# A change to a kernel

A Trainium2 kernel in Tile. Each change is traced through the code before it is run; then its result is given, and at the end why.

## The inputs

From the reference program:

~~~python
D_MODEL = 1024
BATCH = 1
SEQ = 2048
DEPTH = 1
D_MIX = 2 * D_MODEL
A_HEADS = 16
A_HEAD_DIM = 64
A_WIDTH = A_HEADS * A_HEAD_DIM
A_ROT_DIM = A_HEAD_DIM // 4
DILATED_PATTERNS = ((128, 1), (512, 4), (2048, 16))
MLA_HEADS = 8
MLA_Q_RANK = 256
MLA_KV_RANK = 128
MLA_NOPE_DIM = 64
MLA_ROPE_DIM = 32
MLA_V_DIM = 64
MLA_WIDTH = MLA_HEADS * MLA_V_DIM
N_MEM = 256
MEM_HEADS = 4
MEM_HEAD_DIM = 128
MEM_WIDTH = MEM_HEADS * MEM_HEAD_DIM
ROPE_THETA = 500000.0
Q_BLOCK = 128
NORM_EPS = 1e-5
NEG_INF = -1e30
DEEPNORM_ALPHA = (2 * DEPTH) ** 0.25
DEEPNORM_BETA = (8 * DEPTH) ** -0.25
IN_SPLITS = (A_WIDTH, A_WIDTH, A_WIDTH, A_WIDTH,
             MLA_Q_RANK, MLA_KV_RANK, MLA_ROPE_DIM, MLA_WIDTH,
             MEM_WIDTH, MEM_WIDTH)
D_IN = sum(IN_SPLITS)
kernel_name = "hymba_dilated_mla_memory_deepnorm"
_first_inputs = setup_inputs
_narrow_inputs = setup_inputs
~~~

The reference program's inputs, by name, type and shape:

~~~text
x: float32 [1, 2048, 1024]
mem: float32 [1, 256, 1024]
positions: int32 [1, 2048]
g_emb: float32 [1024]
b_emb: float32 [1024]
w_in: float32 [1, 1024, 6048]
g_cq: float32 [1, 256]
g_ckv: float32 [1, 128]
w_uq: float32 [1, 256, 768]
w_ukv: float32 [1, 128, 1024]
w_mem_kv: float32 [1, 1024, 1024]
g_out_a: float32 [1, 1024]
g_out_b: float32 [1, 512]
g_out_m: float32 [1, 512]
w_out: float32 [1, 2048, 1024]
g_post: float32 [1, 1024]
b_post: float32 [1, 1024]
~~~

## The kernel

This version passes the check below. Parts that the changes do not touch are left out, as marked.

~~~python
import math
from collections import deque
from contextlib import ExitStack
import concourse.bass as bass
import concourse.tile as tile
from concourse import mybir
from concourse.masks import make_identity
from concourse._compat import with_exitstack
F32 = mybir.dt.float32
F32R = mybir.dt.float32r
F16 = mybir.dt.float16
BF16 = mybir.dt.bfloat16
# ... lines 13 to 18 left out
S, D, P = 2048, 1024, 128
NT, NCH, NQ = S // P, D // P, S // 512
AH, AE = 16, 64
BH = 8
MH = 4
# ... lines 24 to 29 left out
B_QA, B_KA, B_G, B_V, B_MQ, B_C = 0, 8, 16, 32, 40, 44
# ... lines 31 to 37 left out
def two_pi_parts():
    import numpy as np
    parts, rest = [], 2.0 * math.pi
    for bits in (8, 8, 8):
# ... lines 42 to 44 left out
        parts.append(v)
        rest -= v
    parts.append(float(np.float32(rest)))
    return parts
@with_exitstack
def tile_layer(ctx: ExitStack, tc: tile.TileContext, x, mem, pos, invf, sgn, g_embT, b_embT, g_emb, b_emb, w_in,
               g_cqT, g_ckvT, w_uq, w_ukv, w_mkv, g_outT, w_out, g_post, b_post, out):
    nc = tc.nc
    dram = ctx.enter_context(tc.tile_pool(name="dram", bufs=1, space=DRAM))
    cpool = ctx.enter_context(tc.tile_pool(name="const", bufs=1))
    banks = {}
    def psum(stack, **kinds):
        for kind, (bufs, width) in kinds.items():
            pool = stack.enter_context(tc.tile_pool(name="ps_" + kind, bufs=bufs, space=PSUM, reuse_waits="tile"))
            banks[kind] = (pool, width)
    def bank(kind, dt=F32):
        pool, width = banks[kind]
        return pool.tile([P, (512 if dt == F32 else 1024) * width], dt, tag=kind, name="ps_" + kind)
    def ps_mm():
        return bank("mm")
    def ps_x(dt=F32):
        return bank("x", dt)
    def ps_o():
        return bank("o")
    def in_order(*more):
        return tc.manual_schedule(engines={mybir.EngineType.PE, *more})
    EALL = mybir.EngineType.SP, mybir.EngineType.Activation, mybir.EngineType.DVE, mybir.EngineType.Pool
    def scratch(name, shape, dt=F32):
        return dram.tile(shape, dt, name=name)
    qh_n = scratch("qh_n", [AH, AE, S], F16)
    q_r = scratch("q_r", [AH, 2 * AE, S], F16)
    k_n = scratch("k_n", [AH, 2 * AE, S + WRAP], F16)
    kh_r = scratch("kh_r", [AH, AE, S], F16)
    mraw = scratch("mraw", [AH, 48, P])
    mneg = scratch("mneg", [AH * 8, 256], F16)
    ascale_d = scratch("ascale_d", [P, AH])
    va_d = scratch("va_d", [AH // 2, S + WRAP, 258], F16)
# ... lines 82 to 97 left out
    vb_d = scratch("vb_d", [BH // 2, S, 258], F16)
    un_b = scratch("un_b", [1, BH * 64], BF16)
    ob_d = scratch("ob_d", [S, BH * 64])
    om_d = scratch("om_d", [S, MH * P])
    h_d = scratch("h_d", [S, D])
    mkv_d = scratch("mkv_d", [2 * MH, P, 2, 256])
# ... lines 104 to 107 left out
    ident_h = cpool.tile([P, P], F16, name="ident_h")
# ... lines 109 to 115 left out
    def rsqrt(pool, dst, var, tag, bufs=2, meanwhile=None):
# ... lines 117 to 119 left out
        if meanwhile is not None:
# ... lines 121 to 141 left out
    def mm3(ps, chunks, between=None):
        n = 3 * len(chunks)
        i = 0
        for sh, sl, mh, ml in chunks:
            if between is not None:
# ... lines 147 to 151 left out
    def step():
        if fill:
            f = fill.popleft()
            if f is not None:
# ... lines 156 to 176 left out
    def split_weights(pool, src, n, tag="w", raws=1, raw=None):
        if raw is None:
            raw = pool.tile([P, n], F32, tag=tag + "r", bufs=raws, name="w_raw")
        if src is not None:
            nc.sync.dma_start(out=raw, in_=src)
        wh = pool.tile([P, n], F32, tag=tag + "h", name="w_h")
        nc.scalar.copy(R(wh[:]), raw)
        wl = pool.tile([P, n], F32, tag=tag + "l", name="w_l")
        nc.gpsimd.tensor_tensor(out=R(wl[:]), in0=raw, in1=wh, op=ALU.subtract)
        return wh, wl
    def value_block(vpool, chunks, vnat, unscale, dst, w, vt_bufs=1, both=False):
        amax = vpool.tile([P, NQ], F32, tag="vmx", name="v_amax")
        vt = vpool.tile([P, S], F32, tag="vt", bufs=vt_bufs, name="v_t")
        for n in range(NQ):
            ps = chunks(n)
            nc.scalar.activation(vt[:, n * 512:(n + 1) * 512], ps, AF.Copy, scale=w.un)
# ... lines 193 to 202 left out
        vh = vpool.tile([P, S], F16, tag="vh", bufs=1, name="v_h")
        vl = vpool.tile([P, S], F16, tag="vl", bufs=1, name="v_l")
# ... lines 205 to 209 left out
        def turn(half, src, o):
            def go():
                pt = ps_x(F16)
# ... lines 213 to 218 left out
                else:
                    nc.scalar.copy(vo, pv)
                if half == 1 and o and dst is not None:
                    dst_t = dst.rearrange("(t p) c -> p t c", p=P)
                    nc.sync.dma_start(out=dst_t[:, 0:NT], in_=vnat[:].rearrange("p t h c -> p t (h c)"))
                    nc.sync.dma_start(out=dst_t[:, NT:], in_=vnat[:, 0:WRAP // P].rearrange("p t h c -> p t (h c)"))
            return go
        return [turn(half, src, o) for half in range(2) for src, o in ((vh, 0), (vl, 65))]
    early = ExitStack()
# ... lines 228 to 234 stand in the diff
        hc = [st.enter_context(tc.tile_pool(name=f"hT{n}", bufs=1)).tile([P, 2, NCH, 512], F16, name=f"hT{n}") for n, st in enumerate(hpools)]
        hh, hl = [t[:, 0] for t in hc], [t[:, 1] for t in hc]
        def row(pool, src, n, name, dt=F32):
            t = pool.tile([P, n], dt, bufs=1, name=name)
            nc.sync.dma_start(out=t, in_=AP(src, 0, [[0, P], [1, n]]))
# ... lines 240 to 243 left out
        def root_power(dst, src):
            y = wpool.tile([P, 1], F32, tag="rp", name="rp")
            nc.vector.tensor_scalar(out=y.bitcast(I32), in0=src.bitcast(I32), scalar1=-0.5, scalar2=float(0x5F3759DF + (14 << 23)),
                                    op0=ALU.mult, op1=ALU.add)
            nc.vector.tensor_scalar(out=dst.bitcast(I32), in0=y.bitcast(I32), scalar1=0x7F800000, scalar2=None, op0=ALU.bitwise_and)
        class Block:
            def __init__(self, b, aside=False):
                self.b, self.aside = b, aside
# ... lines 252 to 266 stand in the diff
                nc.tensor.matmul(ps[:, 8:9], ones_f, self.fro, start=True, stop=True, skip_group_check=True)
                self.ws = wpool.tile([P, 1], F32, tag="ws", name="ws")
# ... lines 269 to 275 stand in the diff
                nc.scalar.activation(self.wh, self.raw, AF.Copy, scale=self.ws)
            def low(self):
                if not self.aside:
                    nc.vector.scalar_tensor_tensor(out=self.wl, in0=self.raw, scalar=self.ws, in1=self.wh, op0=ALU.mult, op1=ALU.subtract)
                    return
                nc.scalar.activation(self.raw, self.raw, AF.Copy, scale=self.ws)
                nc.gpsimd.tensor_tensor(out=self.wl, in0=self.raw, in1=self.wh, op=ALU.subtract)
            def split(self):
                if self.fro is None:
                    self.square()
                if self.un is None:
                    self.scale()
                self.high()
                self.low()
                return self
            def parts(self, c):
                f = slice(c * P, (c + 1) * P)
                return self.wh[:, f], self.wl[:, f]
# ... lines 294 to 297 left out
        def meanwhile(n, *blocks):
            for f in (Block.load, Block.square, Block.split)[n:n + 1]:
# ... lines 300 to 308 left out
        def token_bound(gT, bT):
            t = nz.tile([P, 4], F32, bufs=1, name="tb")
            row1 = nz.tile([1, P + 1], F32, bufs=1, name="tb_row")
            one = nz.tile([P, P], F32, bufs=1, name="tb_one")
            nc.vector.memset(one, 1.0)
            j = nz.tile([P, NCH], F32, bufs=1, name="tb_j")
            nc.vector.tensor_reduce(out=t[:, 0:1], in_=gT, axis=AX.X, op=ALU.max, apply_absolute_value=True)
            nc.scalar.activation(j, bT, AF.Square, accum_out=t[:, 1:2])
# ... lines 317 to 321 left out
            nc.tensor.matmul(ps2[:, 1:2], one, t[:, 1:2], start=True, stop=True, skip_group_check=True)
            nc.scalar.activation(t[:, 2:3], ps2[:, 0:1], AF.Square)
            nc.vector.scalar_tensor_tensor(out=t[:, 3:4], in0=t[:, 2:3], scalar=float(D), in1=ps2[:, 1:2], op0=ALU.mult, op1=ALU.add)
            nc.vector.tensor_scalar(out=hbound, in0=t[:, 3:4], scalar1=2.0, scalar2=None, op0=ALU.mult)
            root_power(hs[:, 0:1], hbound[:])
# ... lines 327 to 338 stand in the diff
            for c in range(NCH):
                nc.tensor.matmul(ps[:, 0:1], sq[:, c * P:(c + 1) * P], ones_b, start=(c == 0), stop=(c == NCH - 1))
            if block is not None:
                block.scale(ps)
            t = nz.tile([P, 1], F32, tag="wsum", bufs=2, name="w_sum")
            nc.vector.tensor_copy(t, ps[:, 0:1])
            return t
# ... lines 346 to 349 left out
        def norm_of(raw, norm, block=None):
            head_sums(column_sums(squares(raw, block), block), norm)
        def power_of(i, a, b):
            n, p = norms[:, i, a:b], powers[:, i, a:b]
            if a == 0:
                t = nz.tile([P, 1], F32, tag="wpair", bufs=2, name="w_pair")
# ... lines 356 to 364 left out
        def query_scales():
            power_of(1, 0, 8)
            t = nz.tile([P, 8], F32, bufs=1, name="qs_t")
            m = nz.tile([P, 2], F32, bufs=1, name="qs_m")
# ... lines 369 to 372 left out
            pick = nz.tile([P, AH], F32, bufs=1, name="pick")
# ... lines 374 to 377 left out
            mb = nz.tile([P, P], F32, bufs=1, name="qs_mb")
# ... lines 379 to 381 left out
            af = nz.tile([P, AH], F32, bufs=1, name="qs_af")
            nc.vector.tensor_scalar(out=af, in0=ps[:, 0:AH], scalar1=AE ** -0.5 * 2.0 ** -24, scalar2=None, op0=ALU.mult)
            nc.sync.dma_start(out=ascale_d, in_=af)
        def to_r(t):
            return t.rearrange("p (j r) -> p r j", r=16)
# ... lines 387 to 392 stand in the diff
                if un is not None:
                    self.fold(un)
            def fold(self, un):
                scale = sk.tile([P, 1], F32, tag="st_sc", bufs=4, name="st_sc")
                nc.vector.tensor_tensor(out=scale, in0=self.scale, in1=un, op=ALU.mult)
                self.scale = scale[:]
            def rows(self, d, half=0):
                r0 = 64 * half + 8 * self.d8
                return d[:, r0:r0 + 8, :]
            def take(self, src, n):
                c = slice(n * 512, (n + 1) * 512)
                hi = sk.tile([P, 512], F16, tag="st_h", name="st_h")
                nc.scalar.activation(hi, src, AF.Copy, scale=self.scale)
                nc.sync.dma_start(out=self.rows(qh_n if self.is_q else k_n)[:, :, c], in_=hi)
                if not self.is_q:
                    lo = sk.tile([P, 512], F16, tag="st_l", name="st_l")
# ... lines 409 to 415 stand in the diff
                else:
                    nc.vector.scalar_tensor_tensor(out=lo, in0=src, scalar=self.scale, in1=hi, op0=ALU.mult, op1=ALU.subtract)
                    nc.sync.dma_start(out=self.rows(k_n, 1)[:, :, c], in_=lo)
                    if n == 0:
                        nc.sync.dma_start(out=self.rows(k_n)[:, :, S:S + WRAP], in_=hi[:, 0:WRAP])
                        nc.sync.dma_start(out=self.rows(k_n, 1)[:, :, S:S + WRAP], in_=lo[:, 0:WRAP])
                if n == NQ - 1:
                    nc.sync.dma_start(out=self.rows(q_r, 1) if self.is_q else self.rows(kh_r), in_=self.hr)
                    if self.is_q:
                        nc.sync.dma_start(out=self.rows(q_r), in_=self.lr)
        def tables():
            with tc.tile_pool(name="tg", bufs=1, reuse_waits="tile", side="right") as p0:
# ... lines 428 to 457 left out
        def query_norms(*blocks):
            for d8 in blocks:
                raw = sk.tile([P, D], F32, tag="wq", bufs=1, name="w_raw")
                nc.sync.dma_start(out=raw, in_=w_in[B_QA + d8])
                norm_of(raw, norms[:, 1, d8:d8 + 1])
        def plain(is_q, blocks):
            for d8 in blocks:
                w = Block((B_QA if is_q else B_KA) + d8).load()
                if not is_q:
                    norm_of(w.raw, norms[:, 0, d8:d8 + 1], w)
# ... lines 468 to 474 stand in the diff
        def rotary(is_q):
            base = B_QA if is_q else B_KA
            wa, wb = (Block(base + i).load() for i in range(2))
            for i, w in enumerate((wa, wb)):
                if not is_q:
# ... lines 480 to 483 left out
            sa, sb = Sink(is_q, 0), Sink(is_q, 1)
            for n in range(NQ):
                tb = []
                for which in range(2):
                    t = ro.tile([P, 512], F32, tag=f"trg{which}", name="trg")
                    nc.sync.dma_start(out=t, in_=AP(trig_d[which], n * 512, [[0, 16], [S, 8], [1, 512]]))
                    tb.append(t)
# ... lines 491 to 493 left out
                if is_q and n == 1:
                    values0.append(Block(B_V).split())
                for first, u1, other, u2, op, sink in ((pa, wa.un, pb, wb.un, ALU.subtract, sa), (pb, wb.un, pa, wa.un, ALU.add, sb)):
# ... lines 497 to 503 left out
        def embed(p0):
            gT, bT = (p0.tile([P, NCH], F32, name=z) for z in ("gT", "bT"))
            xs, mvs, pts, two, sums, csum = {}, {}, {}, [], {}, {}
            def load(t):
                xs[t] = p0.tile([P, D], F32, tag="xt", bufs=6, name="xt")
                nc.sync.dma_start(out=xs[t], in_=x[t * P:(t + 1) * P, :])
            def spread(t):
                if t % 2 == 0:
                    mvs[t // 2] = p0.tile([P, 2, 2], F32, tag="mv", bufs=2, name="mv")
                layer_stats(p0, xs[t], mvs[t // 2][:, t % 2, :])
            def roots(t, n, meanwhile=None):
                ts, mv = slice(t, t + n), mvs[t // 2][:, t % 2:t % 2 + n, :]
                nc.vector.tensor_copy(stats[:, 0, ts], mv[:, :, 0])
                rsqrt(p0, stats[:, 1, ts], mv[:, :, 1], "rs", 2, meanwhile)
# ... lines 518 to 529 left out
            def split(i):
                g, n, half, c = place(i)
                hf, pt = p0.tile([P, 2, 256], F32, tag="hf", bufs=2, name="hf"), pts.pop(i)
                for k in range(2):
                    nc.scalar.activation(hf[:, k, :], pt[:, 256 * k:256 * k + 256], AF.Identity, bias=bT[:, c + k:c + k + 1],
                                         scale=gT[:, c + k:c + k + 1])
                nc.scalar.copy(hh[n][:, c:c + 2, half], hf)
                nc.gpsimd.tensor_tensor(out=hl[n][:, c:c + 2, half], in0=hf, in1=hh[n][:, c:c + 2, half], op=ALU.subtract)
# ... lines 538 to 544 stand in the diff
                        nc.tensor.matmul(sums[b][:, half], w, h[n][:, k, half], start=(i % 8 == 0 and k == 0 and j == 0),
                                         stop=(i % 8 == 7 and k == c + 1 and j == 2), skip_group_check=True)
                if i % 8 == 7:
                    sinks[b].take(sums[b][:], n)
            for t, src in ((gT, g_embT), (bT, b_embT)):
                nc.sync.dma_start(out=t, in_=src)
            load(0)
            load(1)
            two.append(Block(B_KA + 2).load())
# ... lines 554 to 570 stand in the diff
                g, k = i // 4 + 1, i % 4
                if g < 8:
                    if k == 0:
                        spread(2 * g)
                    if k == 1:
                        spread(2 * g + 1)
                if i < 32:
                    split(i)
                if g < 8:
                    if k == 1:
                        roots(2 * g, 2)
                    if k == 2:
                        normalise(2 * g)
# ... lines 584 to 604 stand in the diff
            powers = nz.tile([P, 2, 8], F32, bufs=1, name="powers")
            kscale = nz.tile([P, 8], F32, bufs=1, name="kscale")
            qscale = nz.tile([P, 8], F32, bufs=1, name="qscale")
            hbound = nz.tile([P, 1], F32, bufs=1, name="hbound")
            ones_b = nz.tile([P, 1], BF16, bufs=1, name="ones_b")
            same_head = nz.tile([P, P], F32, bufs=1, name="same_head")
            with tc.tile_pool(name="p0", bufs=1, side="right") as p0, in_order(*EALL):
# ... lines 612 to 618 stand in the diff
                with tc.tile_pool(name="sl", bufs=2, reuse_waits="tile", side="right") as sl:
                    plain(True, range(2, 8))
                    rotary(True)
        def gate_chunk(g, w, n, between):
            ps = project(w, n, between)
            sg = gz.tile([P, 512], F32, tag="sg", name="sg")
            nc.scalar.activation(sg, ps, AF.Silu, scale=w.un)
            (nc.gpsimd if 0 < g < 10 else nc.vector).tensor_scalar(out=sg, in0=sg, scalar1=gO[:, g:g + 1], scalar2=None, op0=ALU.mult)
            nc.sync.dma_start(out=gate_d[g * P:(g + 1) * P, n * 512:(n + 1) * 512], in_=sg)
        def gate_block(g, between, w, *after):
            after = [Block(b, g < 10) for b in after]
# ... lines 630 to 633 left out
        with tc.tile_pool(name="va", bufs=2, reuse_waits="tile", side="right") as va, in_order(*EALL):
            ws = [*values0, Block(B_V + 1).load(), *(Block(B_V + b) for b in range(2, 8)), *(Block(B_G + g) for g in range(2))]
            va.tile([P, S], F32, tag="vt", bufs=1, name="v_t")
            vn = [va.tile([P, NT, 2, 129], F16, bufs=1, name=f"va_n{i}") for i in range(2)]
            tiles, rows = {}, []
            scales = va.tile([P, 8], F32, bufs=1, name="v_sc")
            def begin():
                for t in vn:
                    nc.vector.memset(t[:, :, :, 64:65], 1.0)
                rows.extend((row(va, g_emb, D, "ge"), row(va, b_emb, D, "be")))
                for t in range(3):
                    load(t)
            def load(t):
                if t < NT:
                    tiles[t] = va.tile([P, D], F32, tag="hn", bufs=3, name="hn")
                    nc.sync.dma_start(out=tiles[t], in_=x[t * P:(t + 1) * P, :])
# ... lines 650 to 655 left out
            def store(t):
                nc.sync.dma_start(out=h_d[t * P:(t + 1) * P, :], in_=tiles.pop(t))
                load(t + 3)
# ... lines 659 to 667 left out
            def values(b, w, n):
                if n == 0:
                    ws[b + 2].load()
# ... lines 671 to 693 left out
        with tc.tile_pool(name="gm", bufs=2, reuse_waits="tile", side="right") as gm, in_order():
# ... lines 695 to 707 left out
            kz = [gm.tile([P, 2, S], F16, bufs=1, name=f"d1k{i}") for i in range(2)]
# ... lines 709 to 711 left out
            def load_pair(pair):
                qt, kt = gm.tile([P, S], F16, tag="d1q", name="d1q"), kz[pair % 2]
# ... lines 714 to 718 left out
            def maxima(pair):
                q, kt = got.pop()
                if pair + 1 < AH // 2:
                    got.append(load_pair(pair + 1))
# ... lines 723 to 725 left out
                for t in range(16):
                    a, b = max(0, 8 * t - 4), min(128, 8 * t + 12)
                    z = a - (8 * t - 4)
                    jobs.append((q[:, t * P:(t + 1) * P], kr[:, :, :, a:b], wm1[:, :, z:z + b - a]))
                for c in range(4):
                    for t in range(4):
# ... lines 732 to 734 left out
                        jobs.append((q[:, st:st + 509:4], kr[:, :, c:c + 13:4, a:b], wm2[:, :, z:z + b - a]))
                for r in range(16):
                    jobs.append((q[:, r:r + 2033:16], kr[:, :, r:r + 1, :], wm3))
                for i in (16 * p + t for t in range(16) for p in range(3)):
# ... lines 739 to 742 left out
                    for e in range(2):
                        junk = gm.tile([P, 256], BF16, tag="d1j", name="d1j")
                        nc.vector.tensor_tensor_reduce(out=junk[:, 0:n].rearrange("p (a b) -> p a b", a=rhs.shape[2]), in0=o[:, e], in1=mask,
                                                       scale=1.0, scalar=NEG, op0=ALU.add, op1=ALU.max,
                                                       accum_out=mc[:, 48 * e + i:48 * e + i + 1])
# ... lines 748 to 751 left out
                nc.scalar.copy(mr, pt[0:96, 0:P])
# ... lines 753 to 763 left out
        p1.enter_context(in_order())
        def memory_kv(p0):
# ... lines 766 to 768 left out
            for i in range(2):
                t = p0.tile([P, D], F32, tag="mwr", name="memr")
                nc.sync.dma_start(out=t, in_=mem[i * P:(i + 1) * P, :])
                mt.append(t)
            def turn_mem(c):
# ... lines 774 to 778 left out
                nc.scalar.copy(R(memh[:, c:c + 2, :]), pv)
                nc.vector.tensor_tensor(out=R(meml[:, c:c + 2, :]), in0=pv, in1=memh[:, c:c + 2, :], op=ALU.subtract)
            def finish(b, ps):
                t = p0.tile([P, 2, 256], F32, tag="mkv", bufs=2, name="mkv")
                if b < MH:
                    nc.scalar.copy(R(t[:, 0, :]), ps[:, 0:256])
# ... lines 785 to 788 left out
                nc.scalar.copy(vt, ps[:, 0:256])
                def turn():
# ... lines 791 to 793 left out
                    pv = pt[:, 0:256].rearrange("p (k e) -> p k e", k=2)
                    nc.scalar.copy(R(t[:, :, 0:P]), pv)
                    nc.vector.tensor_tensor(out=R(t[:, :, P:2 * P]), in0=pv, in1=t[:, :, 0:P], op=ALU.subtract)
                    nc.sync.dma_start(out=mkv_d[b], in_=t)
                fill.insert(2, turn)
# ... lines 799 to 805 stand in the diff
                    if i == 0:
                        got["ps"] = bank("o")
                    wh, wl = got["w"]
                    for c in range(2 * i, 2 * i + 2):
                        for j, (a, m) in enumerate(((wh, memh), (wh, meml), (wl, memh))):
                            nc.tensor.matmul(got["ps"][:, 0:256], R(a[:, c, :]), R(m[:, c, :]), start=(c == 0 and j == 0),
# ... lines 812 to 815 left out
            blocks = [block(b) for h in range(MH) for b in (MH + h, h)]
# ... lines 817 to 825 left out
        with tc.tile_pool(name="pm", bufs=2, reuse_waits="tile", side="right") as pm:
# ... lines 827 to 840 left out
            mx3 = pm.tile([P, 256], F16, bufs=1, name="mx3")
# ... lines 842 to 845 left out
        with tc.tile_pool(name="ma", bufs=2, reuse_waits="tile", side="right") as ma:
            scale = P ** -0.5
            def memory_chunk(h, n, kk, mv, qh, ql):
# ... lines 849 to 853 left out
                def scores(i):
# ... lines 855 to 862 left out
                    nc.scalar.activation(pr, sc[:, 0:256], AF.Exp, bias=nm[:, 1:2], scale=scale, accum_out=den)
                    nc.vector.reciprocal(rd[:, i:i + 1], den)
                    prs[i] = pr
                def turn(i):
# ... lines 867 to 871 left out
                    nc.scalar.copy(R(pth[:, :, qs]), pv)
# ... lines 873 to 893 left out
            for h in range(MH):
# ... lines 895 to 897 left out
                nc.sync.dma_start(out=mv, in_=mkv_d[MH + h])
                after = [Block(B_MQ + h + 1)] if h + 1 < MH else [Block(B_C + b) for b in range(2)]
                for n in range(NQ):
# ... lines 901 to 904 left out
                    nc.scalar.activation(R(qh[:]), ps, AF.Copy, scale=w.un)
                    nc.vector.scalar_tensor_tensor(out=R(ql[:]), in0=ps, scalar=w.un, in1=qh, op0=ALU.mult, op1=ALU.subtract)
# ... lines 907 to 912 left out
        with tc.tile_pool(name="cl", bufs=2, reuse_waits="tile", side="right") as cl:
# ... lines 914 to 928 left out
            for blocks, width, gain, dst in (((0, 1), 256, gq, (cqh_d, cql_d)), ((2,), 128, gk, (ckh_d, ckl_d))):
                after = Block(B_C + blocks[-1] + 1)
                def norm(n, raw, sqs, blocks=blocks, width=width, gain=gain, dst=dst):
                    c = slice(n * 512, (n + 1) * 512)
                    pss = ps_x()
                    for i, sq in enumerate(sqs):
                        nc.tensor.matmul(pss, ones, sq, start=(i == 0), stop=(i == len(sqs) - 1))
# ... lines 936 to 938 left out
                    nc.scalar.activation(ta, tb, AF.Square)
# ... lines 940 to 943 left out
                    for i in range(len(blocks)):
# ... lines 945 to 947 left out
                        nc.scalar.copy(R(ch[:]), cn)
# ... lines 949 to 952 left out
                for n in range(NQ):
                    raw, sqs = [], []
                    meanwhile(n, after)
                    for i, w in enumerate(ws):
                        ps = ready.pop(0) if ready else project(w, n, step)
                        cr = cl.tile([P, 512], F32, tag=f"cr{i}", bufs=3, name="cr")
                        nc.scalar.activation(cr, ps, AF.Copy, scale=w.un)
                        sq = cl.tile([P, 512], F32, tag=f"sq{i}", bufs=2, name="sq")
                        nc.scalar.activation(sq, ps, AF.Square, scale=w.un)
                        raw.append(cr)
                        sqs.append(sq)
                    fill.extend([None] * 3 + [lambda n=n, raw=raw, sqs=sqs, norm=norm: norm(n, raw, sqs)])
                ws = [after]
            sq = cl.tile([P, 4, P], F32, tag="cr0", bufs=3, name="wv_sq")
            nc.sync.dma_start(out=sq, in_=w_ukv[4:8].rearrange("b p r -> p b r"))
            nc.scalar.activation(sq, sq, AF.Square, scale=gk)
            def bounds():
                pt = ps_x()
                for b in range(4):
                    nc.tensor.matmul(pt[:, b:b + 1], sq[:, b, :], ones[:, 0:1], start=(b == 0), stop=(b == 3), skip_group_check=True)
# ... lines 973 to 984 left out
            fill.append(bounds)
            with tc.tile_pool(name="kr", bufs=2, reuse_waits="tile", side="right") as kr:
                w, after = ws[0], Block(B_G + 10)
                nc.vector.tensor_tensor(out=sg, in0=sg, in1=w.un, op=ALU.mult)
                for n in range(NQ):
# ... lines 990 to 994 left out
                    nc.vector.scalar_tensor_tensor(out=t1, in0=ps[0:32, :], scalar=w.un[0:32, :], in1=tb[0][0:32, :], op0=ALU.mult, op1=ALU.mult)
# ... lines 996 to 1001 left out
                    nc.scalar.copy(R(kh[:]), t1)
# ... lines 1003 to 1007 left out
        def value_set(pool):
            return [pool.tile([P, n, 258], F16, name=f"v{i}") for i, n in ((1, 16), (2, 16), (3, 16))]
# ... lines 1010 to 1027 left out
        def repeat_parts(h, i):
            ks, qs, q1, kk = sets[h % 2]
            c = slice(512 * (i % 4), 512 * (i % 4) + 512 + (WRAP if i == 3 else 0))
            if i < 4:
                nc.scalar.copy(kk[0:64, c], ks[0:64, c])
            else:
                nc.vector.tensor_copy(q1[0:64, c], qs[64:128, c])
        with tc.tile_pool(name="up", bufs=2, side="right", reuse_waits="tile") as up:
            def all_weights(src, n, blocks, name):
                hi = up.tile([P, blocks, n], F32, bufs=1, name=name + "h")
                lo = up.tile([P, blocks, n], F32, bufs=1, name=name + "l")
                for b in range(0, blocks, 512 // n):
                    part = slice(b, b + 512 // n)
                    raw = up.tile([P, 512 // n, n], F32, tag=tags.popleft(), name="w_raw")
                    nc.sync.dma_start(out=raw, in_=src[part].rearrange("b p n -> p b n"))
                    nc.scalar.copy(R(hi[:, part, :]), raw)
                    nc.gpsimd.tensor_tensor(out=R(lo[:, part, :]), in0=raw, in1=hi[:, part, :], op=ALU.subtract)
                return hi, lo
# ... lines 1046 to 1048 left out
            vn = [up.tile([P, 4, 2, 129], F16, bufs=1, name=f"vb_n{i}") for i in range(2)]
            for t in vn:
                nc.vector.memset(t[:, :, :, 64:65], 1.0)
            def split_store(src, dh, dl, engine):
                h = up.tile([P, 512], F32, tag="uh", name="uh")
                nc.scalar.copy(R(h[:]), src)
# ... lines 1055 to 1058 left out
            def up_chunk(n):
                c = slice(n * 512, (n + 1) * 512)
                lat = {}
                def load():
                    cq = up.tile([P, 4, 512], F32, tag="cq", bufs=1, name="cq")
                    ck = up.tile([P, 2, 512], F32, tag="ck", bufs=1, name="ck")
                    for i, d in enumerate((cqh_d, cql_d)):
                        nc.sync.dma_start(out=cq[:, 2 * i:2 * i + 2, :], in_=d[:, :, c].rearrange("i p s -> p i s"))
                    nc.sync.dma_start(out=ck[:, 0, :], in_=ckh_d[:, c])
                    nc.sync.dma_start(out=ck[:, 1, :], in_=ckl_d[:, c])
                    tb = up.tile([P, 2, 512], F32, tag="ut", bufs=1, name="ut")
                    for which in range(2):
                        nc.sync.dma_start(out=tb[:, which, :], in_=AP(trig_d[which], 8 * S + n * 512, [[0, 8], [S, 16], [1, 512]]))
                    lat.update(cq=cq, ck=ck, tb=tb)
                def up_q(b):
                    ps = ps_x() if b < 4 else bank("x")
# ... lines 1075 to 1098 left out
                def values(b):
                    ps = up_kv(4 + b)
                    vh = up.tile([P, 512], F16, tag="vh", name="vh")
                    nc.scalar.activation(vh, ps, AF.Copy, scale=vscale[:, 1, b:b + 1])
                    vl = up.tile([P, 512], F16, tag="vl", name="vl")
                    nc.vector.scalar_tensor_tensor(out=vl, in0=ps, scalar=vscale[:, 1, b:b + 1], in1=vh, op0=ALU.mult, op1=ALU.subtract)
                    lat["v", b] = vh, vl
                def turn(b):
                    pt = bank("o", F16)
# ... lines 1108 to 1112 left out
                    nc.scalar.copy(vnat[:, :, :, 0:64], pv[:, 0])
# ... lines 1114 to 1119 left out
                return [load, _, _, _, _, q[0], q[1], q[2], _, _, q[3], r[0], r[1], v[0], _, t[0], v[1], k[0], _, k[1], v[2], t[1], v[3], t[2],
# ... lines 1121 to 1125 left out
            two = [after]
            for g in range(10, 13):
                two = gate_block(g, pace, two[0], *((B_G + g + 1,) if g < 12 else (B_G + 14, B_G + 15)))
            drain()
        s0 = early.enter_context(ExitStack())
        sets[0] = head_set(s0.enter_context(tc.tile_pool(name="s0", bufs=1, side="right", reuse_waits="tile")), WRAP, F16)
        load_head(0)
        for n in (3, 0, 1, 2):
            for g, w in zip((14, 15), two):
                gate_chunk(g, w, n, step)
            if n == 3:
                hpools[3].close()
                vs0 = early.enter_context(ExitStack())
                vsets[0] = value_set(vs0.enter_context(tc.tile_pool(name="vs0", bufs=1, side="right", reuse_waits="tile")))
# ... lines 1140 to 1144 left out
    def probabilities(pool, ps, scale, lo_engine, hi_engine=None, bufs=(4, 6), pair=None, select=None):
        pf = pool.tile([P, W2], F32, tag="pf", bufs=bufs[0], name="pf")
        nc.scalar.activation(pf, ps, AF.Exp, bias=shift_t, scale=scale)
        ph, pl = pair or [pool.tile([P, W2], F16, tag=tag, bufs=bufs[1], name=tag) for tag in ("ph", "pl")]
        if select is not None:
            select(pf)
            if hi_engine is None:
                pipe.slow.append((pipe.n + 1.5, lambda: nc.scalar.activation(ph, pf, AF.Copy)))
            else:
                pipe.slow.append((pipe.n + 1.5, lambda: hi_engine.tensor_copy(ph, pf)))
            pipe.slow.append((pipe.n + 1.5, lambda: lo_engine.tensor_tensor(out=pl, in0=pf, in1=ph, op=ALU.subtract)))
            return ph, pl
        elif hi_engine is None:
# ... lines 1158 to 1160 left out
        pipe.later.append(lambda: lo_engine.tensor_tensor(out=pl, in0=pf, in1=ph, op=ALU.subtract))
# ... lines 1162 to 1168 left out
    class Pipeline:
# ... lines 1170 to 1177 left out
        def push(self, scores, values, hold=0):
# ... lines 1179 to 1187 left out
            self.wait.append((values, got))
            self.lows(hold)
            self.due(self.n + 0.75)
        def push_two(self, a, b):
            got = []
            for scores, values in (a, b):
                finish = scores()
                self.lows(0)
                got.append((values, finish()))
# ... lines 1197 to 1209 left out
    hq = ctx.enter_context(tc.tile_pool(name="hq", bufs=1))
    class Head:
# ... lines 1212 to 1226 left out
        def product(self, ps, t, n):
            if t % 4 == 0 and n == 0:
                self.mc = hq.tile([P, 4, NQ], F32, tag="lmc", name="lmc")
            nc.tensor.matmul(ps, R(self.qh[0:96, t * P:(t + 1) * P]), R(self.kh[0:96, n * 512:(n + 1) * 512]), start=True, stop=True)
        def max_step(self, m, i):
            t, n = 4 * m + i // NQ, i % NQ
            ps = ps_x()
            self.product(ps, t, n)
# ... lines 1235 to 1245 left out
    late = ctx.enter_context(ExitStack())
    m0 = late.enter_context(ExitStack())
# ... lines 1248 to 1250 left out
    def latent_units(h):
# ... lines 1252 to 1263 left out
        def unit(n, k2):
            c = slice(n * 512, (n + 1) * 512)
            early = h == n == 0 and k2 < 2
            def scores():
                ps = bank("s")
# ... lines 1269 to 1307 left out
        for n in range(NQ):
            for k2 in range(8):
                if (n, k2) == (0, 0 if h else 2):
                    begin()
                if h < 5 and n in (1, 2):
                    if k2 == 0:
                        raws.append(load_raw(la, len(woh), 1))
                    if k2 == 6:
                        high(wo0, raws.pop())
# ... lines 1317 to 1320 left out
    def maxima_ahead():
        for h in range(BH):
            for m in range(NQ):
                for i in range(16):
                    if 64 * h + 16 * m + i >= 16:
                        heads[h].max_step(m, i)
                        if i == 15:
                            heads[h].max_end()
                            ended.append((heads[h], m))
# ... lines 1330 to 1338 left out
    p3, ps3 = ctx.enter_context(ExitStack()), ExitStack()
    psum(ps3, s=(3, 2))
    sets[1] = head_set(p3.enter_context(tc.tile_pool(name="s1", bufs=1, reuse_waits="tile")), WRAP, F16)
    vs1 = p3.enter_context(tc.tile_pool(name="vs1", bufs=1, reuse_waits="tile"))
    vsets[1] = value_set(vs1)
    da = p3.enter_context(tc.tile_pool(name="da", bufs=2, reuse_waits="tile"))
# ... lines 1345 to 1379 left out
    def keep_in(u, pf, bare):
        lo, hi = 512 * bare[0], 512 * bare[-1] + 512
        if u >= 8:
            v = pf[:, lo:hi].rearrange("p (r i) -> p r i", i=P)
            for c in (1, -1):
                nc.gpsimd.affine_select(out=v, in_=v, pattern=[[0, (hi - lo) // P], [c, P]], base=64,
# ... lines 1386 to 1388 left out
        v = pf[:, lo:hi].rearrange("p (k h a b) -> p k h a b", h=2, a=shape[0], b=shape[1])
        for half, c in ((0, 1), (1, -1)):
            nc.gpsimd.affine_select(out=v[:, :, half], in_=v[:, :, half], base=0, channel_multiplier=-c,
                                    pattern=[[0, (hi - lo) // 256], [c * coef[0], shape[0]], [c * coef[1], shape[1]]],
# ... lines 1393 to 1404 left out
    class Out:
        def __init__(self, pair, e, g):
            self.pair, self.e, self.g, self.stage, self.n, self.po, self.lo = pair, e, g, stage[g][pair % STB[g]], 0, None, 0
        def add(self, items):
            if self.po is None:
# ... lines 1410 to 1420 left out
    def head_units(pair, e, vals):
# ... lines 1422 to 1424 left out
        def score(u, two):
            ps = bank("s")
            bare = BARE.get(u, ())
            select = (lambda pf: keep_in(u, pf, bare)) if bare else None
            for i, (blocks, mask) in enumerate(two):
# ... lines 1430 to 1432 left out
                for kt, qt in ((ks, qs), (kk, q1)):
                    c0 = 0
                    for n, key, q_ap in blocks:
# ... lines 1436 to 1440 left out
                        nc.tensor.matmul(o, kt[:, key], q, start=(i in bare and kt is ks and first), stop=(kt is kk and c0 == 512), skip_group_check=True)
# ... lines 1442 to 1452 left out
        def unit1(u):
            def scores():
                return score(u, [first1 if u == 0 else two1(4 * u), two1(4 * u + 2)])
            def values(pp):
                if u == 0:
                    kp = []
                    for i, t in enumerate(pp):
                        c = da.tile([P, P], F16, tag=f"kp{i}", name="kp")
# ... lines 1461 to 1503 left out
    def all_units():
        vals = vals0
        for h in range(AH):
# ... lines 1507 to 1521 left out
            else:
                lvp = late.enter_context(tc.tile_pool(name="lv", bufs=1, side="right", reuse_waits="tile"))
                lv.extend(lvp.tile([P, NT * 258], F16, name=f"lv{i}") for i in range(2))
                msets[0] = head_set(m0.enter_context(tc.tile_pool(name="m0", bufs=1, side="right", reuse_waits="tile")))
# ... lines 1526 to 1554 left out
    with ExitStack() as p4:
        EARLY = 10
        TURN0 = ((7, 3, 0), (7, 3, 1), (7, 3, 2), (7, 3, 3))
        fp = p4.enter_context(tc.tile_pool(name="fin", bufs=1, reuse_waits="tile"))
# ... lines 1559 to 1561 left out
        wo0 = p4.enter_context(tc.tile_pool(name="wo0", bufs=1, reuse_waits="tile"))
# ... lines 1563 to 1566 left out
        def load_raw(pool, c, bufs=2):
# ... lines 1568 to 1570 left out
        def high(pool, raw):
            woh.append(pool.tile([P, D], F32, name=f"woh{len(woh)}"))
            nc.scalar.copy(R(woh[-1][:]), raw)
        def low(pool, raw, engine):
            c = len(wol)
            wol.append(pool.tile([P, D], F32, name=f"wol{c}"))
            engine.tensor_tensor(out=R(wol[c][:]), in0=raw, in1=woh[c], op=ALU.subtract)
        y_of, gates = {}, {}
        class Prep:
            def __init__(self, t):
                self.t, self.rows = t, slice(t * P, (t + 1) * P)
            def load(self):
                t, W = self.t, AH * 65
                self.oa = oa = fp.tile([P, 2, AH, 65], F32, tag="oa", name="oa")
                nc.sync.dma_start(out=oa[:, 0], in_=AP(oa_d[0], t * P * W, [[W, 8], [8 * W, 16], [1, W]]))
                nc.sync.dma_start(out=oa[:, 1], in_=AP(oa_d[1], (512 * (t % 4) + t // 4) * W, [[64 * W, 8], [4 * W, 16], [1, W]]))
# ... lines 1587 to 1602 left out
            def two(self):
# ... lines 1604 to 1618 left out
            def squares(self, *groups):
                if not hasattr(self, "ss"):
                    self.ss = fp.tile([P, 4], F32, tag="ss", bufs=2, name="ss")
                for g in groups:
                    a, b = self.GROUPS[g]
                    junk = fp.tile([P, D], BF16, tag="junk", name="junk")
                    nc.scalar.activation(junk[:, 0:b - a], self.y[:, a:b], AF.Square, accum_out=self.ss[:, g:g + 1])
            def roots(self):
                ms = fp.tile([P, 3], F32, tag="ms", name="ms")
                nc.vector.tensor_scalar(out=ms[:, 0:1], in0=self.ss[:, 0:1], scalar1=1.0 / 1024, scalar2=None, op0=ALU.mult)
                nc.vector.tensor_scalar(out=ms[:, 1:3], in0=self.ss[:, 1:3], scalar1=1.0 / 512, scalar2=None, op0=ALU.mult)
                self.rs = fp.tile([P, 3], F32, tag="rsg", bufs=2, name="rsg")
                (rsqrt_bits if self.t == 0 else rsqrt)(fp, self.rs, ms, "rb" if self.t == 0 else "rf")
# ... lines 1632 to 1646 left out
        sums, done = {}, {}
# ... lines 1648 to 1664 left out
        la = la_pool.enter_context(tc.tile_pool(name="la", bufs=2, reuse_waits="tile"))
        msets[1] = head_set(m1.enter_context(tc.tile_pool(name="m1", bufs=1, reuse_waits="tile")))
        w0, waiting = [], []
        def low_pool():
            m0.close()
            w0.append(late.enter_context(tc.tile_pool(name="wl0", bufs=1, side="right", reuse_waits="tile")))
        def next_low(load):
            if waiting:
                low(w0[0], waiting.pop(), nc.gpsimd)
            if load:
                waiting.append(load_raw(la, len(wol), 1))
# ... lines 1676 to 1693 left out
        with in_order(*EALL):
# ... lines 1695 to 1699 left out
            wr = wr_pool.enter_context(tc.tile_pool(name="wr", bufs=1, side="right", reuse_waits="tile"))
# ... lines 1701 to 1756 left out
        rest = p4.enter_context(tc.tile_pool(name="wo1", bufs=1, reuse_waits="tile"))
        with in_order(*EALL):
# ... lines 1759 to 1771 left out
            yp = p4.enter_context(tc.tile_pool(name="y1", bufs=1, reuse_waits="tile"))
            ys.append([yp.tile([P, 2 * D], F32, name=f"y{i}_1") for i in "hl"])
# ... lines 1774 to 1798 left out
        for d8 in range(8):
# ... lines 1800 to 1837 left out
def kernel(**inputs):
# ... lines 1839 to 1843 left out
    args = [nc.dram_tensor(f"in_{n}_dram", a.shape, mybir.dt.from_np(a.dtype), kind="ExternalInput").ap() for n, a in arrays.items()]
    shape, dtype = _OUT
    args.append(nc.dram_tensor("out_0_dram", shape, mybir.dt.from_np(np.dtype(dtype)), kind="ExternalOutput").ap())
# ... lines 1847 to 1850 left out
~~~

## The check

Each version is built for the chip and then run in the instruction-level simulator with its race detector on. The run must end, and the outputs must be finite and agree with the reference within bounds. A version can fail by a data race, a semaphore race, a deadlock, NaN or inf, wrong values, a read of memory that it has not written, or a refusal by the build. The simulator fills memory that was never written with NaN and refuses most reads of bytes that still belong to an earlier tile. Tile gives a tile its slot at its first write; tiles of one tag take their slots in the order in which the code first writes them, while other ready work may be reordered; a deadlock over slots is found when the kernel is built.

## Change 1, to the kernel above

~~~diff
--- before.py
+++ after.py
@@ -228,7 +228,7 @@
     sets, msets, vsets = [None, None], [None, None], [None, None]
     with ExitStack() as p1:
         psum(p1, mm=(3, 1), x=(3, 1), o=(2, 1))
-        wpool = p1.enter_context(tc.tile_pool(name="w1", bufs=3, reuse_waits="tile"))
+        wpool = p1.enter_context(tc.tile_pool(name="w1", bufs=4, reuse_waits="tile"))
         gz = p1.enter_context(tc.tile_pool(name="gz", bufs=2, reuse_waits="tile"))
         gO = gz.tile([P, NT], F32, bufs=1, name="gO")
         hpools = [p1.enter_context(ExitStack()) for n in range(NQ)]
@@ -252,15 +252,16 @@
                 self.raw = self.fro = self.un = None
             def load(self):
                 if self.raw is None:
-                    self.raw = wpool.tile([P, D], F32, tag="wr", bufs=2, name="w_raw")
+                    self.raw = wpool.tile([P, D], F32, tag="wr", bufs=3, name="w_raw")
                 nc.sync.dma_start(out=self.raw, in_=w_in[self.b])
                 return self
-            def square(self, sq=None):
+            def square(self):
                 if self.raw is None:
                     self.load()
                 self.wl = wpool.tile([P, D], F16, tag="wl", name="w_l")
                 self.fro = wpool.tile([P, 1], F32, tag="fro", name="fro")
-                nc.scalar.activation(self.wl[:].bitcast(BF16) if sq is None else sq, self.raw, AF.Square, accum_out=self.fro)
+                self.sq = self.wl[:].bitcast(BF16)
+                nc.scalar.activation(self.sq, self.raw, AF.Square, accum_out=self.fro)
                 return self
             def scale(self, ps=None):
                 ps = ps or ps_x()
@@ -269,7 +270,7 @@
                 root_power(self.ws[:], ps[:, 8:9])
                 t = wpool.tile([P, 1], F32, tag="rp", name="rp")
                 nc.vector.reciprocal(t, self.ws)
-                self.un = wpool.tile([P, 1], F32, tag="un", bufs=4, name="un")
+                self.un = wpool.tile([P, 1], F32, tag="un", bufs=6, name="un")
                 nc.vector.tensor_tensor(out=self.un, in0=t, in1=hs[:, 1:2], op=ALU.mult)
             def high(self):
                 self.wh = wpool.tile([P, D], F16, tag="wh", name="w_h")
@@ -327,12 +328,13 @@
             nc.vector.reciprocal(hs[:, 1:2], hs[:, 0:1])
             for z in (gT, bT):
                 nc.vector.tensor_scalar(out=z, in0=z, scalar1=hs[:, 0:1], scalar2=None, op0=ALU.mult)
+        def row_of_squares():
+            return nz.tile([P, D], BF16, tag="wsq", bufs=1, name="w_sq")
         def squares(raw, block=None):
-            sq = nz.tile([P, D], BF16, tag="wsq", bufs=2, name="w_sq")
-            if block is None:
-                nc.scalar.activation(sq, raw, AF.Square)
-            else:
-                block.square(sq)
+            if block is not None:
+                return block.square().sq
+            sq = row_of_squares()
+            nc.scalar.activation(sq, raw, AF.Square)
             return sq
         def column_sums(sq, block=None):
             ps = ps_x()
@@ -387,6 +389,7 @@
         class Sink:
             def __init__(self, is_q, d8, un=None):
                 self.is_q, self.d8, self.un = is_q, d8, un
+                self.by_class = nc.scalar.copy
                 self.hr = None
                 self.lr = sl.tile([P, S], F16, tag="st_lr", name="st_lr") if is_q else None
                 self.scale = (qscale if is_q else kscale)[:, d8:d8 + 1]
@@ -409,7 +412,7 @@
                 if self.hr is None:
                     self.hr = sk.tile([P, S], F16, tag="st_hr", name="st_hr")
                 hr = self.hr[:].rearrange("p (r j) -> p r j", r=16)[:, :, n * 32:(n + 1) * 32]
-                nc.scalar.copy(hr, to_r(hi[:]))
+                self.by_class(hr, to_r(hi[:]))
                 if self.is_q:
                     lr = self.lr[:].rearrange("p (r j) -> p r j", r=16)[:, :, n * 32:(n + 1) * 32]
                     nc.vector.scalar_tensor_tensor(out=lr, in0=to_r(src), scalar=self.scale, in1=to_r(hi[:]), op0=ALU.mult, op1=ALU.subtract)
@@ -468,7 +471,7 @@
                     power_of(0, d8, d8 + 1)
                 w.split()
                 if not is_q:
-                    query_norms(2 * (d8 - 4), 2 * (d8 - 4) + 1)
+                    query_norms(*range(3 * (d8 - 5), min(8, 3 * (d8 - 4))))
                 sink = Sink(is_q, d8, w.un)
                 for n in range(NQ):
                     sink.take(project(w, n)[:], n)
@@ -538,7 +541,7 @@
             def product(i, b):
                 g, n, half, c = place(i)
                 if i % 8 == 0:
-                    sums[b] = bank(("mm", "o")[b])
+                    sums[b] = bank(("mm", "mm", "o")[b])
                 for k in (c, c + 1):
                     wh, wl = two[b].parts(k)
                     for j, (w, h) in enumerate(((wh, hh), (wh, hl), (wl, hh))):
@@ -554,17 +557,20 @@
             load(2)
             load(3)
             two.append(Block(B_KA + 3).load())
-            sinks = [Sink(False, d8) for d8 in (2, 3)]
+            sinks = [Sink(False, d8) for d8 in (2, 3, 4)]
+            for s in sinks:
+                s.by_class = nc.gpsimd.tensor_copy
             load(4)
+            two.append(Block(B_KA + 4).load())
             token_bound(gT, bT)
             bounds_begin()
             spread(0)
-            roots(0, 1, lambda: spread(1))
+            spread(1)
+            roots(0, 2)
             normalise(0)
             csum[0] = squares(two[0].raw, two[0])
-            roots(1, 1)
             normalise(1)
-            LAGS = (2, 4)
+            LAGS = (2, 5, 8)
             for i in range(32 + max(LAGS)):
                 if i < 32:
                     turn(i)
@@ -584,21 +590,29 @@
                         normalise(2 * g + 1)
                         for t in range(2 * g + 3, min(2 * g + 5, NT)):
                             load(t)
-                if i in (0, 2):
-                    k = i // 2
+                if i == 0:
+                    csum[0] = column_sums(csum[0], two[0])
+                    two[0].high()
+                    two[0].low()
+                if i in (1, 4):
+                    k = (i + 2) // 3
+                    csum[k] = squares(two[k].raw, two[k])
+                for b in range(3):
+                    if 0 <= i - LAGS[b] < 32:
+                        product(i - LAGS[b], b)
+                if i in (2, 5):
+                    k = (i + 1) // 3
                     csum[k] = column_sums(csum[k], two[k])
-                    two[k].high()
-                    two[k].low()
-                if i == 1:
-                    csum[1] = squares(two[1].raw, two[1])
-                if i in (4, 5):
-                    k = i - 4
+                if i in (3, 6):
+                    two[i // 3].high()
+                    two[i // 3].low()
+                if i in (4, 6, 7):
+                    k = {4: 0, 6: 1, 7: 2}[i]
                     head_sums(csum[k], norms[:, 0, 2 + k:3 + k])
                     power_of(0, 2 + k, 3 + k)
                     sinks[k].fold(two[k].un)
-                for b in range(2):
-                    if 0 <= i - LAGS[b] < 32:
-                        product(i - LAGS[b], b)
+                if i == 34:
+                    nc.gpsimd.memset(row_of_squares()[:, 0:2], 0.0)
         values0 = []
         with tc.tile_pool(name="nz", bufs=1, reuse_waits="tile", side="right") as nz, tc.tile_pool(name="sk", bufs=2, reuse_waits="tile", side="right") as sk:
             norms = nz.tile([P, 2, 8], F32, bufs=1, name="norms")
@@ -612,7 +626,7 @@
                 embed(p0)
             nc.sync.dma_start(out=gO, in_=g_outT)
             tables()
-            plain(False, range(4, 8))
+            plain(False, range(5, 8))
             with tc.tile_pool(name="ro", bufs=1, reuse_waits="tile", side="right") as ro:
                 rotary(False)
                 query_scales()
@@ -799,7 +813,7 @@
             def block(b):
                 got = {}
                 def weigh():
-                    raw = wpool.tile([P, D], F32, tag="wr", bufs=2, name="w_raw") if b in (MH, 0) else None
+                    raw = wpool.tile([P, D], F32, tag="wr", bufs=3, name="w_raw") if b in (MH, 0) else None
                     wh, wl = split_weights(p0, w_mkv[b], D, "mw", 2, raw)
                     got["w"] = wh[:].rearrange("p (c f) -> p c f", c=NCH), wl[:].rearrange("p (c f) -> p c f", c=NCH)
                 def part(i):
~~~

### Trace

1. Hunks in order.
 - `wpool` goes from `bufs=3` to `bufs=4`: tags wl, wh, fro, ws and rp gain a slot.
 - Tag `wr` goes from 2 to 3 slots. `square` loses its `sq` argument and keeps `self.sq`, a BF16 view of `wl`.
 - Tag `un` goes from 4 to 6 slots.
 - `wsq` goes from 2 slots to 1. `squares(raw, block)` now returns the block's own view.
 - `Sink.by_class` defaults to `nc.scalar.copy` and writes `hr` (tag `st_hr`).
 - `query_norms` ranges change; `sums[b]` uses banks mm, mm, o.
 - `embed` has three sinks (2, 3, 4), three blocks, and `by_class` on GpSimd. `roots(0, 2)` replaces two calls, and `LAGS = (2, 5, 8)`.
 - The loop body is reordered, with a memset at `i == 34`.
 - `plain(False, range(5, 8))` starts one block later. The memory `wr` tile says 3 slots.

2. `wpool`. The F16 rows wl and wh are 2048 bytes each, so one more slot of each adds 4096 bytes. One more `wr` slot adds 4096, and fro, ws, rp and un add little. `wsq` gives back 2048 bytes. The growth is about 8 KiB while `wpool` lives, but the other pools open with it are partly left out, so the total cannot be formed. Both requests for `wr` now say `bufs=3`, so they agree.

3. `square`. `self.sq = self.wl[:].bitcast(BF16)` is written by the ACTIVATE with `AF.Square`, then read by `sq[:, c * P:(c + 1) * P]` in `column_sums`. Is that view overwritten too early? `low()` writes `self.wl`. For block 0, `column_sums` comes before `low` at i=0. For block 1 the squares are at i=1, the sums at i=2 and `low` at i=3. For block 2 these are 4, 5 and 6. Each write follows the matmul that reads, on the same tile, and Tile orders it. Closed. `squares(raw, block)` formerly returned an `sq` that was passed into `square`; the new return names the bytes actually written.

4. First product per block. Block 0: `high`/`low` at i=0, product at i=2. Block 1: at i=3, product at i=5. Block 2: at i=6, product at i=8. The parts exist before each first use. `scale` runs inside `column_sums` through `block.scale(ps)`, so `ws` exists before `high`. Closed.

5. Folded scales. `sinks[k].fold(two[k].un)` runs at i=4, 6 and 7. The first takes occur where the lagged index is 7: i=9, 12 and 15. Each fold precedes its take. The tag `st_sc` has `bufs=4` for three live scales. Closed.

6. PSUM. `psum(p1, mm=(3, 1), x=(3, 1), o=(2, 1))` fills eight banks, all of PSUM. Sums 0 and 1 each hold an mm bank and sum 2 an o bank. At i=10 sum 0 opens its second group in the third mm bank; at i=13 sum 1 takes the bank freed by sum 0's take at i=9. If the takes progress, no bank is short. Other users inside the left-out `turn` are not visible.

7. `query_norms`: d8=5 gives `range(0, 3)`, d8=6 gives `range(3, 6)`, d8=7 gives `range(6, 8)`. All eight blocks are covered once. Keys 2, 3 and 4 come from `embed`, 5 to 7 from `plain`, 0 and 1 from `rotary`. Closed.

8. Third sink: how many `st_hr` tiles are live together? In `take`, `if self.hr is None:` is followed by `self.hr = sk.tile([P, S], F16, tag="st_hr", name="st_hr")`. There is no `bufs` there, and the pool is `tc.tile_pool(name="sk", bufs=2, ...)`. So `st_hr` has two slots, and the diff leaves that alone.
 The trips: `product(i - LAGS[b], b)` calls `sinks[b].take(sums[b][:], n)` when the lagged index is 7, 15, 23 or 31.
 - Sink 0 takes at i=9, 17, 25, 33.
 - Sink 1 takes at i=12, 20, 28, 36.
 - Sink 2 takes at i=15, 23, 31, 39.
 Sink 0's first write takes one slot at i=9, sink 1's takes the other at i=12, and sink 2 needs a third at i=15.

9. When is the first slot freed? The last access to sink 0's tile is the DMA under `if n == NQ - 1:`, `self.rows(kh_r), in_=self.hr`, after its fourth take at i=33. Its second quarter is only written at i=17. Sink 1's tile lasts until i=36. Neither is released by i=15.

10. Can the schedule move sink 0's remaining takes ahead of sink 2's first write? That write is `self.by_class(hr, to_r(hi[:]))`, with `by_class = nc.gpsimd.tensor_copy`, so it is on GpSimd. `embed(p0)` runs under `in_order(*EALL)`, which holds PE, SP, Activation, DVE and Pool in code order. Sink 0's copies at i=17, 25 and 33 come behind it on the Pool queue, which the Trainium skill describes as strict FIFO. The `hl` subtraction in `split(i)` for i=16 onwards is also on GpSimd, so the later products cannot be fed either. The i=15 copy waits for sink 0's release; that release waits for the i=33 copy; and that copy is behind the i=15 copy. The cycle closes.

11. Could a different slot arise? Only the order of n hides in `place`, left out, but any order needs four takes per sink, and sink 0's last comes at i=33. Sink 2's first is at i=15 whatever n is, and the tile is made at the first take. A DMA placed at an earlier take would still leave later copies into the same tile, so its lifetime does not shorten. The suspicion stands.

12. Was the earlier version tight? It had sinks 2 and 3 alone, two tiles for two slots, and the following `plain` sinks came one at a time. The change raised other tags (`wr`, `un`, wpool) for the third block but left `st_hr` at two.

13. Remaining places. The GpSimd copy reads `hi` and writes `hr`, both F16 in SBUF, which the engine may do. The memset at i=34 writes two columns of the single `wsq` slot, which nothing reads; GpSimd may write SBUF. `roots(0, 2)` follows both `spread` calls that fill `mvs[0]`. The loop reaches i=39, so `product(31, 2)` runs; `split` is guarded by `i < 32`. These close.

14. Weighing. The three-way use of the two-slot `st_hr` tag is certain under the fixed engine order and is found when the kernel is built. A space overflow from about 8 KiB cannot be summed and has no printed support. The forecast is a deadlock over slots: the Pool copy of sink 2 at i=15 waits for sink 0's tile, which finishes only after i=33.

Verdict before the run: it deadlocks (chance of passing: 4 in 100).

### Result

The version deadlocked.

~~~text
DeadlockException: Deadlock detected!
Tile w_raw_1639 (needed by I-1640, InstDMACopy from kernel.py::464) is waiting for a slot of tag 'wq' of pool 'sk' (bufs=1); all of that tag's slots are held by w_raw_1621.
Tile w_l_1811 (needed by I-1813, InstActivation from kernel.py::264) is waiting for a slot of tag 'wl' of pool 'w1' (bufs=4); all of that tag's slots are held by w_l_1587, w_l_226, w_l_294, w_l_374.
Tile w_raw_2242 (needed by I-2243, InstDMACopy from kernel.py::256) is waiting for a slot of tag 'wr' of pool 'w1' (bufs=3); all of that tag's slots are held by w_raw_1585, w_raw_1809, w_raw_2033.
Tile st_hr_830 (needed by I-831, InstTensorCopy from kernel.py::415) is waiting for a slot of tag 'st_hr' (without tag= or offset=, a tile's tag is its name) of pool 'sk' (bufs=2); all of that tag's slots are held by st_hr_595, st_hr_707.
Tile hf_926 (needed by I-927, InstActivation from kernel.py::537) is waiting for a slot of tag 'hf' (without tag= or offset=, a tile's tag is its name) of pool 'p0' (bufs=2); all of that tag's slots are held by hf_846, hf_879.
Tile xt_935 (needed by I-936, InstDMACopy from kernel.py::512) is waiting for a slot of tag 'xt' (without tag= or offset=, a tile's tag is its name) of pool 'p0' (bufs=6); all of that tag's slots are held by xt_466, xt_625, xt_627, xt_776, xt_778, xt_933.
If the tiles on a line above must be live at the same time, raise bufs= for their tag or give some of them another tag.
  line 1861, in kernel: with tile.TileContext(nc, schedule_with_timeline_sim=True) as tc:
~~~

## Trying a fix

Steps 8 to 10 found this fault. The message's `st_hr_830` is sink 2's row, written by the `InstTensorCopy` at line 415; `st_hr_595` and `st_hr_707` are the rows of sinks 0 and 1, holding both slots of `sk`. The third sink needs a third slot.

~~~diff
--- before.py
+++ after.py
@@ -411,5 +411,5 @@
                     lo = sk.tile([P, 512], F16, tag="st_l", name="st_l")
                 if self.hr is None:
-                    self.hr = sk.tile([P, S], F16, tag="st_hr", name="st_hr")
+                    self.hr = sk.tile([P, S], F16, tag="st_hr", bufs=3, name="st_hr")
                 hr = self.hr[:].rearrange("p (r j) -> p r j", r=16)[:, :, n * 32:(n + 1) * 32]
                 self.by_class(hr, to_r(hi[:]))
~~~

Three rows are live from i=15 to i=33, and three slots hold them, so the Pool copy no longer waits for one behind it. The other lines of the message look downstream of that wait. The row adds 4096 bytes per partition while `sk` is open, on top of about 8 KiB from the change in `wpool`, less the 2048 bytes that `wsq` gives back. A space refusal is the main risk, since left-out pools prevent a total; a second slot cycle in left-out lines is the lesser one. Chance of passing: 80 in 100.

The patched version passed the check.

The run confirms that a third `st_hr` slot clears the deadlock, that the other waits in the message went with it, and that the 4096 bytes more per partition still fit; the patched version was not run on a chip. The patch cures the fault and adds no order. It gives up that space and no part of the change. Whether `bufs=4` on `wpool` or the new `un` count is needed was not tested alone.

## Why change 1 failed

The rule that decides the case is that the tiles of one tag that are live at once may not exceed its `bufs` when their releases stand behind the waiting write in a fixed engine order. It comes from the build's message and from the code. Before the change, `embed` made two sinks for the two slots that `sk` gives by default, and each later sink of `plain` came alone.

On a chip. The build stops while the instructions are being ordered, so no program exists and nothing reaches a chip.

The trace in hindsight. The forecast of a deadlock was right, and steps 8 to 10 decided it and hold: three live sinks for two slots, no release before i=33, and Pool held in code order.

Step 6 left open the PSUM banks used in the omitted `turn`, step 11 the order inside the omitted `place`, and step 2 the space total. The patched version differs only by the third `st_hr` slot, and it builds and passes. So the banks suffice and the space fits, while the order inside `place` was not shown and did not matter. No second fault appeared.

To carry over. When a change runs one more instance of an object side by side in an in-order loop, list every tag whose tile the object keeps across iterations, including those the diff leaves alone, and compare the number live at once with that tag's `bufs`, taking the pool's default where the call gives none.
